# A change to a kernel

A Trainium2 kernel in raw Bass. Each change is traced through the code before it is run; then its result is given, and at the end why.

## The inputs

From the reference program:

~~~python
D_MODEL = 1024
BATCH = 1
SEQ = 512
DEPTH = 2
LRU_WIDTH = D_MODEL
LRU_BLOCKS = 8
LRU_BLOCK_W = LRU_WIDTH // LRU_BLOCKS
CONV_W = 4
LRU_C = 8.0
MLA_HEADS = 8
QK_NOPE = 128
QK_ROPE = 64
QK_HEAD = QK_NOPE + QK_ROPE
V_HEAD = D_MODEL // MLA_HEADS
Q_RANK = 256
KV_RANK = 128
ROPE_THETA = 10000.0
Q_BLOCK = 128
D_FF = -(-8 * D_MODEL // (3 * 256)) * 256
EPS = 1e-6
D_IN = LRU_WIDTH + Q_RANK + KV_RANK + QK_ROPE + 2 * D_MODEL
IN_SPLIT_POINTS = (LRU_WIDTH,
                   LRU_WIDTH + Q_RANK,
                   LRU_WIDTH + Q_RANK + KV_RANK,
                   LRU_WIDTH + Q_RANK + KV_RANK + QK_ROPE,
                   LRU_WIDTH + Q_RANK + KV_RANK + QK_ROPE + D_MODEL)
DEPTH_2 = 1
D_MIX = D_MODEL
MLSTM_WIDTH = D_MIX // 2
MLSTM_HEADS = 4
MLSTM_HEAD_DIM = MLSTM_WIDTH // MLSTM_HEADS
MLSTM_CHUNK = 64
CONV_WIDTH = 4
POOL_WIDTH = D_MIX - MLSTM_WIDTH
POOL_WINDOWS = (2, 4, 8, 16)
POOL_GROUPS = len(POOL_WINDOWS)
N_EXPERTS = 32
TOP_K = 4
def setup_inputs(seed=0):
    out = dict(first_inputs(seed))
    for name, value in second_inputs(seed + 1).items():
        if name != "x":
            out[name + "_2"] = value
    return out
def setup_inputs(seed=0):
    import zlib
    import numpy as np
    out = dict(_drawn_inputs(seed))
    spreads = {}
    factors = {'lru_ba': 8.0,
     'lru_bx': 4.388,
     'q_norm_g': 8.0,
     'kv_norm_g': 5.631,
     'ig_b_2': 64.0,
     'b_gate_2': 8.0,
     'b_up_2': 24.771,
     'b_down_2': 8.0,
     'head_norm_g_2': 2.855}
    for name, (base, spread) in spreads.items():
        noise = np.random.default_rng([zlib.crc32(name.encode()), seed]).standard_normal(out[name].shape)
        drawn = base * np.exp(spread * noise) if base else spread * noise
        out[name] = __import__('jax').numpy.asarray(drawn.astype(out[name].dtype))
    for name, factor in factors.items():
        out[name] = (out[name] * factor).astype(out[name].dtype)
    return out
~~~

## The kernel

This version passes the check below. Parts that the changes do not touch are left out, as marked.

~~~python
from contextlib import ExitStack
import numpy as np
import concourse.bass as bass
from concourse import mybir
F32 = mybir.dt.float32
F32R = mybir.dt.float32r
BF16 = mybir.dt.bfloat16
I32 = mybir.dt.int32
U32 = mybir.dt.uint32
ACT = mybir.ActivationFunctionType
ALU = mybir.AluOpType
AX = mybir.AxisListType
P = 128
D = 1024
S = 512
KD = D // P
# ... lines 17 to 19 left out
NOPE, ROPE = 128, 64
QR, KVR = 256, 128
DFF = 2816
NF = DFF // P // 2
# ... lines 24 to 28 left out
KB = 1024
# ... lines 30 to 40 left out
RAW_SLOTS, W_SLOTS = 4, 3
SLOT = 2048
class Signals:
    def __init__(self, nc, ctx, names, at):
        self.sem = {n: ctx.enter_context(nc.semaphore(n)) for n in names.split()}
        self.count = {n: 0 for n in self.sem}
        self.at, self.known = at, dict(at)
    def inc(self, name, number=None, also=(), n=1):
        self.count[name] += n
        for key in [(name, number), *also]:
            self.at[key] = (name, self.count[name])
        return self.sem[name], n
    def event(self, name, number=None):
        sem, value = self.known[name, number] if self.known else (next(iter(self.sem)), 1)
        return self.sem[sem], value
# ... lines 56 to 65 left out
    for half in range(2):
# ... lines 67 to 76 left out
    for kind, i, _ in W_CHUNKS:
# ... lines 78 to 83 left out
def split3(pe, out, lhi, llo, rhi, rlo, start, stop):
    pe.matmul(out, lhi, rhi, start=start, stop=False)
    pe.matmul(out, lhi, rlo, start=False, stop=False)
    return pe.matmul(out, llo, rhi, start=False, stop=stop)
# ... lines 88 to 108 left out
def layer_loads(sp, l, sg, m, W):
# ... lines 110 to 118 left out
    for n, (kind, i, _) in enumerate(CHUNKS):
# ... lines 120 to 122 left out
        raw = m["RAW"][:, slot, :]
# ... lines 124 to 126 left out
        elif kind in ("lru", "q", "ga", "gb"):
# ... lines 128 to 148 left out
        else:
            half, j = divmod(i, KD)
# ... lines 151 to 160 left out
def layer_act(act, sg, m, b, chunks=None):
# ... lines 162 to 213 left out
    for n, (kind, i, _) in enumerate(W_CHUNKS):
# ... lines 215 to 295 left out
    for q in range(2 * NF):
        half, j = divmod(q, NF)
# ... lines 298 to 308 left out
def layer_dve(v, sg, m, b):
# ... lines 310 to 312 left out
    def ada():
# ... lines 314 to 317 left out
        acc, raw = m["acc"][:, i % 2, :], m["RAW"][:, c % RAW_SLOTS, :]
# ... lines 319 to 415 left out
    for n, (kind, i, _) in enumerate(W_CHUNKS):
# ... lines 417 to 487 left out
            v.scalar_tensor_tensor(m["to"][:], m["tgb"][:, h, :], 1.0, b[7][:], ALU.add, ALU.mult).then_inc(*sg.inc("step_dve"))
# ... lines 489 to 502 left out
    def residual(kind, i, count, gain, also=()):
# ... lines 504 to 513 left out
    for q in range(2 * NF):
        half, j = divmod(q, NF)
# ... lines 516 to 534 left out
def layer_pe(pe, sg, m, b):
# ... lines 536 to 595 left out
    for kind, i in (("ga", 2), ("ga", 3), ("gb", 0), ("gb", 1), ("gb", 2), ("gb", 3)):
# ... lines 597 to 603 left out
        ins = split3(pe, out[:], m["ckvh"][:, tok], m["ckvl"][:, tok], ukv_hi[:, c:c + 512], ukv_lo[:, c:c + 512], True, True)
# ... lines 605 to 608 left out
    for h in range(-2, HEADS):
# ... lines 610 to 622 left out
        if h + 2 < HEADS:
# ... lines 624 to 640 left out
            ins.then_inc(*sg.inc("pe_step", also=[("kn_acc", a), *([("w_used", W_INDEX["uq", 0])] if a == 3 else []), *([("w_used", W_INDEX["uq", 1]), ("w_used", W_INDEX["ukv", 0])] if a == 7 else [])]))
# ... lines 642 to 670 left out
    for half in range(2):
        for j in range(NF):
            dense("fi", half * NF + j)
        for j in range(KD):
# ... lines 675 to 678 left out
            pe.wait_ge(*sg.event("ffl", half * NF + NF - 1))
# ... lines 680 to 682 left out
            ins.then_inc(*sg.inc("pe_step", also=[("acc", g), ("w_used", n)]))
START_SIGNALS = """st_x st_k st_c st_pos st_dve st_xt st_ev st_sin"""
def start_program(engine, who, sg, m, b, W):
# ... lines 686 to 692 left out
    if who == "dve":
# ... lines 694 to 714 left out
        v.tensor_scalar(k, a, float(np.pi), -2 * float(np.pi), ALU.is_gt, ALU.mult).then_inc(*sg.inc("st_dve"))
# ... lines 716 to 738 left out
def tensors(nc, ctx):
    m = {}
    def at(name, kib, shape, dtype=F32):
        m[name] = nc.alloc_sbuf_tensor_at(name, [shape[0], *shape[1:]], dtype, offset=BASE + int(kib * KB))
# ... lines 743 to 782 left out
    at("posi", 160, [P, S], I32)
# ... lines 784 to 791 left out
    up = lambda size: (size + 31) // 32 * 32
    o = up(int(202.125 * KB) + K_KEPT * 4)
    mix_tensors(at, o)
    moe_tensors(at)
    for name, n, dt in (("vec", NVEC, F32), ("mod", 48, F32), ("acc", 512, F32), ("idb", P, BF16), ("maskb", P, BF16),
# ... lines 797 to 799 left out
        at(name, o / KB, shape, dt)
        o += up(n * (2 if dt == BF16 else 4))
    assert BASE + o <= 229368, o
    return m
BASE = 16512
def program(nc, W, at, phases=("layers", "mix", "moe")):
    with ExitStack() as ctx:
        m = tensors(nc, ctx)
        b = [ctx.enter_context(nc.psum_tensor(f"bank{i}", [P, 512], F32)) for i in range(8)]
        start = Signals(nc, ctx, START_SIGNALS, at.setdefault("start", {}))
        layer = Signals(nc, ctx, LAYER_SIGNALS, at.setdefault("layer", {}))
        mix = Signals(nc, ctx, MIX_SIGNALS, at.setdefault("mix", {}))
        route = Signals(nc, ctx, ROUTE_SIGNALS, at.setdefault("route", {}))
# ... lines 813 to 819 stand in the diff
        done = ctx.enter_context(nc.semaphore("written"))
        after_mix = (DEPTH if layers else 0) + 2
        block = ctx.enter_context(nc.Block())
        def phase_end(eng, n):
            eng.drain().then_inc(arrived, 1)
            eng.wait_ge(go, n)
        def gather(sp):
            sp.wait_ge(arrived, 4)
            sp.sem_clear(arrived)
            sp.nop().then_inc(go, 1)
        def blocks(eng, who):
            eng.wait_ge(*route.event("bei"))
            return eng.value_load(m["bei"][0:1, NB:NB + 1], min_val=1, max_val=MAXB)
        def zero_results(pool, first, count):
            with pool.Fori(0, count) as i:
                rows = W["ybuf"][bass.ds((first + i) * P, P), :].rearrange("p (n d) -> p n d", d=P)
                zero = m["zero"][:].rearrange("p (o d) -> p o d", o=1).broadcast_to([P, KD, P])
                pool.dma_start(rows, zero).then_inc(zeroed, 16)
        def phases_of(eng, who, layer_part, moe_part):
            if who != "pool":
                start_program(eng, who, start, m, b, W)
            else:
                eng.memset(m["zero"][:], 0.0)
            phase_end(eng, 1)
            if layers:
                with eng.Fori(0, DEPTH) as l:
# ... lines 846 to 852 stand in the diff
            phase_end(eng, after_mix)
            if experts:
                route_program(eng, who, route, m, b, W, moe)
                moe_part(eng, blocks(eng, who))
                phase_end(eng, after_mix + 1)
                final_program(eng, who, final, m, W, moe)
        @block.sync
        def _(sp):
            start_program(sp, "sp", start, m, b, W)
            gather(sp)
            if layers:
                with sp.Fori(0, DEPTH) as l:
# ... lines 865 to 869 left out
                    sp.nop().then_inc(go, 1)
# ... lines 871 to 894 left out
def constants():
# ... lines 896 to 901 left out
    half = ROPE // 2
# ... lines 903 to 921 left out
    for at, name in ((V2_FIN, "final_norm_g"), (V2_N1, "norm1_g_2"), (V2_CW, "conv_w_2"), (V2_HN, "head_norm_g_2"),
                     (V2_PS, "pool_scale_2"), (V2_N2, "norm2_g_2")):
# ... lines 924 to 934 left out
EXPERTS, TOP = 32, 4
EPS_COL = K_E5
MAXB = S * TOP // P + EXPERTS
MIN_BLOCKS = S * TOP // P
# ... lines 939 to 954 left out
def mix_program(engine, who, sg, m, b, W):
# ... lines 956 to 959 left out
    if who == "sp":
        sp = engine
# ... lines 962 to 966 left out
        for n, (kind, i) in enumerate(MIX_CHUNKS):
# ... lines 968 to 974 left out
            sp.dma_start(m["RAW"][:, n % RAW_SLOTS, :].rearrange("p (k n) -> p k n", k=KD), src).then_inc(*sg.inc(f"mix_raw{n % RAW_SLOTS}", also=[("raw", n)], n=16))
        return
    if who == "act":
        act = engine
        fed = [0]
        def feed(upto):
            while fed[0] <= min(upto, CC - 1):
                n = fed[0]
                act.wait_ge(*sg.event("raw", n))
                if n >= W_SLOTS:
                    act.wait_ge(*sg.event("w_used", n - W_SLOTS))
                act.activation(m["WHI"][:, n % W_SLOTS, :], m["RAW"][:, n % RAW_SLOTS, :], ACT.Copy).then_inc(*sg.inc("mix_hi", n))
                fed[0] += 1
        for t in range(2):
# ... lines 989 to 996 left out
            act.activation(m["rstd"][:], b[4][:], ACT.Sqrt, bias=K[:, e:e + 1], scale=1.0 / D).then_inc(*sg.inc("mix_out_act", also=[("root", t)]))
        for k in range(KD):
            act.wait_ge(*sg.event("h", k))
            act.activation(HH[:, k, :], m["nh"][:, k % 2, :], ACT.Copy).then_inc(*sg.inc("mix_out_act", also=[("hh", k)]))
        feed(1)
        tanh_n = 0
        for n, (kind, i) in enumerate(MIX_CHUNKS):
            feed(n + 2)
            g = MIX_FIRST[kind, i]
            if kind == "qk":
                for j in range(2):
# ... lines 1008 to 1010 left out
                    act.activation(m["xpad"][:, j, 3:3 + S], b[(g + j) % 4][:], ACT.Copy).then_inc(*sg.inc("mix_free_act", also=[("free", g + j)]))
                for j in range(2):
# ... lines 1013 to 1015 left out
                    act.activation(m["stm"][:, j, :], m["qk"][:, 2 * i + j, :], ACT.Tanh, scale=0.5).then_inc(*sg.inc("mix_out_act", also=[("qkt", 2 * i + j)]))
            elif kind == "v":
                for j in range(4):
                    act.wait_ge(*sg.event("acc", g + j))
                    act.activation(m["v2"][:, j, i * 256:(i + 1) * 256], b[(g + j) % 4][:, 0:256], ACT.Copy).then_inc(*sg.inc("mix_free_act", also=[("free", g + j)]))
                if i == 0:
                    act.wait_ge(*sg.event("row_abs"))
                    act.activation(m["row"][0:4, 2, :], m["row"][0:4, 1, :], ACT.Exp, scale=-1.0).then_inc(*sg.inc("mix_out_act", also=[("row_exp", None)]))
                else:
                    act.wait_ge(*sg.event("row_m"))
                    act.activation(m["row"][0:4, 2, :], m["row"][0:4, 1, :], ACT.Exp, scale=-1.0).then_inc(*sg.inc("mix_out_act", also=[("row_em", None)]))
            elif kind == "o":
                for j in range(2):
                    act.wait_ge(*sg.event("acc", g + j))
                    act.activation(m["tho"][:, 2 * i + j, :], b[(g + j) % 4][:], ACT.Tanh, scale=0.5).then_inc(*sg.inc("mix_free_act", also=[("free", g + j)]))
            elif kind == "u":
                for j in range(2):
# ... lines 1033 to 1035 left out
                    act.activation(m["upad"][:, j, 16:16 + S], b[(g + j) % 4][:], ACT.Copy).then_inc(*sg.inc("mix_free_act", also=[("free", g + j), ("u", 2 * i + j)]))
                if i:
                    break
        for j in range(4):
            act.wait_ge(*sg.event("yp", j))
            act.activation(HH[:, 4 + j, :], m["yp"][:, j, :], ACT.Copy).then_inc(*sg.inc("mix_out_act", also=[("yph", j)]))
# ... lines 1042 to 1053 left out
        for h in range(MH):
            act.wait_ge(*sg.event("var", h))
            act.activation(m["hr"][:, h, :], b[h][:], ACT.Sqrt, bias=K[:, K_E5:K_E5 + 1], scale=1.0 / MD).then_inc(*sg.inc("mix_out_act", also=[("hroot", h)]))
        for h in range(MH):
            act.wait_ge(*sg.event("ym", h))
            act.activation(HH[:, h, :], m["hm"][:, h, :], ACT.Copy).then_inc(*sg.inc("mix_out_act", also=[("ymh", h)]))
        for i in range(4):
            feed(MIX_AT["out", i] + 2)
    if who == "dve":
        v = engine
        fed = [0]
        def feed(upto):
            while fed[0] <= min(upto, CC - 1):
                n = fed[0]
                v.wait_ge(*sg.event("mix_hi", n))
                v.tensor_tensor(m["WLO"][:, n % W_SLOTS, :], m["RAW"][:, n % RAW_SLOTS, :], f(m["WHI"])[:, n % W_SLOTS, :],
                                        ALU.subtract).then_inc(*sg.inc("mix_used", n, also=[("w", n)]))
# ... lines 1071 to 1093 left out
        for n, (kind, i) in enumerate(MIX_CHUNKS):
# ... lines 1095 to 1122 left out
            elif kind == "v" and i == 0:
# ... lines 1124 to 1135 left out
                v.tensor_tensor(row(0), row(0), row(4), ALU.subtract).then_inc(*sg.inc("mix_dve"))
# ... lines 1137 to 1144 left out
            elif kind == "u":
# ... lines 1146 to 1149 left out
                for j in range(2):
# ... lines 1151 to 1168 left out
                    v.tensor_tensor(pl[:, 0:w], pl[:, 0:w], u[:, 16:16 + w], ALU.subtract).then_inc(*sg.inc("mix_out_dve", also=[("pooled", gi)]))
# ... lines 1170 to 1173 left out
        for j in range(4):
            v.wait_ge(*sg.event("yp", j))
            v.wait_ge(*sg.event("yph", j))
            v.tensor_tensor(HL[:, 4 + j, :], m["yp"][:, j, :], f(HH)[:, 4 + j, :], ALU.subtract).then_inc(*sg.inc("mix_out_dve", also=[("ypl", j)]))
# ... lines 1178 to 1212 left out
        for h in range(MH):
            v.wait_ge(*sg.event("ym", h))
            v.wait_ge(*sg.event("ymh", h))
            v.tensor_tensor(HL[:, h, :], m["hm"][:, h, :], f(HH)[:, h, :], ALU.subtract).then_inc(*sg.inc("mix_out_dve", also=[("yml", h)]))
# ... lines 1217 to 1223 left out
    if who == "pe":
# ... lines 1225 to 1237 left out
        for n, (kind, i) in enumerate(MIX_CHUNKS):
# ... lines 1239 to 1243 left out
            for j in range(MIX_GROUPS[kind]):
# ... lines 1245 to 1253 left out
                ins.then_inc(*sg.inc("mix_pe", also=[("acc", g + j), *([("w_used", n)] if j == MIX_GROUPS[kind] - 1 else [])]))
# ... lines 1255 to 1269 left out
def mlstm_pe(pe, m, b, sg, one):
# ... lines 1271 to 1279 left out
    for h in range(MH):
        sel = m["sel4"][0:4, h * P:(h + 1) * P]
# ... lines 1282 to 1284 left out
        pe.matmul(b[0][:], sel, m["row"][0:4, 5, :], start=True, stop=True).then_inc(*sg.inc("mix_pe", also=[("nmb", h)]))
# ... lines 1286 to 1312 left out
    ins = pe.matmul(b[5][:, s * P:S], one, pm, start=(s == 0), stop=(s == 3))
    if s == 3:
        ins.then_inc(*sg.inc("mix_pe", also=[("numden", h)]))
def mix_tensors(at, tail):
# ... lines 1317 to 1332 left out
    for name, shape in (("vec2", [P, NV2]), ("tri", [P, P]), ("inv", [P, 16]), ("gcol", [P, 16]), ("sel4", [4, MH * P])):
        at(name, o / KB, shape)
        size = 4
        for n in shape[1:]:
            size *= n
        o += (size + 31) // 32 * 32
    return o
ROUTE_SIGNALS = """ro_small ro_bias ro_act ro_dve ro_pe ro_pool ro_store ro_step"""
NB = MAXB + 1
# ... lines 1342 to 1348 stand in the diff
        return self.known.get(("total", sem), ("", 1))[1]
    def close(self):
        for sem, count in self.count.items():
            self.at["total", sem] = (sem, count)
    def event(self, name, number=None, loop=None, back=0):
        if not self.known:
            return self.sem["mo_pe"], loop + 1
        sem, value = self.known[name, number]
        total = self.total(sem)
        return self.sem[sem], loop * total + (value + total * ((sem in MOE_SEEDED) - back))
def route_program(engine, who, sg, m, b, W, mo):
# ... lines 1360 to 1362 left out
    if who == "sp":
        sp = engine
        for dst, src in ((m["wr"][:], W["w_router_2"][0].rearrange("(k p) e -> p k e", p=P)),
                         (m["brow"][:], W["b_router_2"]),
                         (m["lt"][:], W["consts"][:, K_LT:K_LT + P]), (m["i32"][:], W["consts"][:, K_I32:K_I32 + EXPERTS]),
                         (m["i48"][:], W["consts"][:, K_I48:K_I48 + NB + 1]), (m["i128"][:], W["consts"][:, K_I128:K_I128 + P])):
            sp.dma_start(dst, src).then_inc(*sg.inc("ro_small", also=[("rsmall", None)], n=16))
        for j in range(3):
            for i, name in enumerate(("b_gate_2", "b_up_2", "b_down_2")):
                sp.dma_start(m["bf"][32 * j:32 * j + 32, i * D:(i + 1) * D], W[name][0]).then_inc(*sg.inc("ro_bias", also=[("bias", None)], n=16))
        for t in range(NT):
            sp.wait_ge(*sg.event("evac", 2 * t + 1))
            sp.dma_start(W["h2tok"][t * P:(t + 1) * P, :], m["h2t"][:, t, :]).then_inc(*sg.inc("ro_store", also=[("stored", None)], n=16))
        sp.wait_ge(*sg.event("bei"))
        return
    if who == "act":
        act = engine
        for k in range(KD):
            if k >= 2:
                act.wait_ge(*sg.event("sq_used", k - 2))
            act.activation(m["sqm"][:, k % 2, :], X[:, k, :], ACT.Square).then_inc(*sg.inc("ro_act", k, also=[("sq", k)]))
        act.wait_ge(*sg.event("stat"))
        act.activation(m["rstdm"][:], b[4][:], ACT.Sqrt, bias=K[:, K_E5:K_E5 + 1], scale=1.0 / D).then_inc(*sg.inc("ro_act", "root", also=[("root", None)]))
        for g in range(16):
            act.wait_ge(*sg.event("tg", g))
            dst = m["h2t" if g < 8 else "x2t"][:, g % 8 // 2, (g % 2) * 512:(g % 2 + 1) * 512]
            act.activation(dst, b[g % 4][:], ACT.Copy).then_inc(*sg.inc("ro_act", ("evac", g), also=[("evac", g)]))
            if g == 7:
                act.wait_ge(*sg.event("nmx"))
                for t in range(NT):
# ... lines 1393 to 1398 stand in the diff
        v.reciprocal(m["rstdm"][:], m["rstdm"][:]).then_inc(*sg.inc("ro_step"))
        v.wait_ge(*sg.last("ro_step"))
        for k in range(KD):
            v.scalar_tensor_tensor(m["h2T"][:, k, :], X[:, k, :], vec[:, V2_N2 + k:V2_N2 + k + 1], m["rstdm"][:],
                                        ALU.mult, ALU.mult).then_inc(*sg.inc("ro_dve", also=[("h2", k)]))
        v.wait_ge(*sg.event("logits"))
        L, mx, mi = m["L"], m["mxm"], m["mi"]
        v.tensor_copy(L[:], b[5][:, 0:P]).then_inc(*sg.inc("ro_step"))
        v.wait_ge(*sg.last("ro_step"))
        for t in range(NT):
            ins = v.max(mx[:, 8 * t:8 * t + 8], L[:, 32 * t:32 * t + 32])
        ins.then_inc(*sg.inc("ro_step"))
        v.wait_ge(*sg.last("ro_step"))
        for t in range(NT):
            v.max_index(mi[:, 8 * t:8 * t + 8], mx[:, 8 * t:8 * t + 8], L[:, 32 * t:32 * t + 32])
# ... lines 1414 to 1418 left out
        oh = m["oh"]
        for k in range(TOP):
            for t in range(NT):
                ins = v.tensor_scalar(oh[:, k, t * 32:t * 32 + 32], m["i32"][:], m["mif"][:, 8 * t + k:8 * t + k + 1], None, ALU.is_equal)
        ins.then_inc(*sg.inc("ro_step"))
        v.wait_ge(*sg.last("ro_step"))
        v.tensor_tensor(m["M"][:], oh[:, 0, :], oh[:, 1, :], ALU.add).then_inc(*sg.inc("ro_step"))
        v.wait_ge(*sg.last("ro_step"))
        v.tensor_tensor(m["M"][:], m["M"][:], oh[:, 2, :], ALU.add).then_inc(*sg.inc("ro_step"))
        v.wait_ge(*sg.last("ro_step"))
        v.tensor_tensor(m["M"][:], m["M"][:], oh[:, 3, :], ALU.add).then_inc(*sg.inc("ro_dve", also=[("M", None)]))
        v.wait_ge(*sg.event("ranks"))
        cnt, nb, incl, excl, be = m["cnt"][:], m["nb"][:], m["incl"][:], m["excl"][:], m["bef"][:]
        rk, rb, sr, pr = m["rk"][:], m["rb"][:], m["sr"][:], m["pr"][:]
        v.tensor_copy(rk, b[6][:, 0:P])
# ... lines 1434 to 1437 left out
        for j in range(1, NT):
            v.scalar_tensor_tensor(nb, cnt, float(P * j), nb, ALU.is_gt, ALU.add).then_inc(*sg.inc("ro_step"))
# ... lines 1440 to 1442 left out
        v.tensor_scalar(be, m["i48"][:], incl[:, 0:1], None, ALU.is_ge).then_inc(*sg.inc("ro_step"))
        v.wait_ge(*sg.last("ro_step"))
        for e in range(1, EXPERTS):
            v.scalar_tensor_tensor(be, m["i48"][:], incl[:, e:e + 1], be, ALU.is_ge, ALU.add).then_inc(*sg.inc("ro_step"))
            v.wait_ge(*sg.last("ro_step"))
# ... lines 1448 to 1453 stand in the diff
        v.tensor_scalar(rb, rk, float(P), None, ALU.is_ge).then_inc(*sg.inc("ro_step"))
        v.wait_ge(*sg.last("ro_step"))
        for j in range(2, NT):
            v.scalar_tensor_tensor(rb, rk, float(P * j), rb, ALU.is_ge, ALU.add).then_inc(*sg.inc("ro_step"))
            v.wait_ge(*sg.last("ro_step"))
        v.scalar_tensor_tensor(rk, rb, -float(P), rk, ALU.mult, ALU.add).then_inc(*sg.inc("ro_step"))
        v.wait_ge(*sg.last("ro_step"))
        for t in range(NT):
            ins = v.tensor_tensor(sr[:, t * 32:t * 32 + 32], rb[:, t * 32:t * 32 + 32], excl, ALU.add)
        ins.then_inc(*sg.inc("ro_step"))
        v.wait_ge(*sg.last("ro_step"))
        for k in range(TOP):
            for src, dst in ((sr, "bk"), (rk, "pk")):
                v.tensor_tensor(pr, oh[:, k, :], src, ALU.mult).then_inc(*sg.inc("ro_step"))
                v.wait_ge(*sg.last("ro_step"))
                v.tensor_reduce(m[dst][:, 4 * k:4 * k + 4], pr.rearrange("p (t e) -> p t e", e=32), AX.X, ALU.add).then_inc(*sg.inc("ro_step"))
# ... lines 1470 to 1476 stand in the diff
                v.wait_ge(*sg.event("ohp_used", n - 2))
            v.tensor_scalar(m["ohp"][:, n % 2, :], m["i128"][:], m["pk"][:, n:n + 1], None, ALU.is_equal)
            v.tensor_scalar(m["ohb"][:, n % 2, :], m["i48"][:], m["bk"][:, n:n + 1], vec[:, V2_TOK + t:V2_TOK + t + 1],
                                 ALU.is_equal, ALU.mult).then_inc(*sg.inc("ro_dve", also=[("ohp", n)]))
        v.wait_ge(*sg.event("tokens"))
        v.tensor_copy(m["tokcol"][:], b[7][:, 0:NB + 1]).then_inc(*sg.inc("ro_dve", also=[("tokcol", None)]))
# ... lines 1483 to 1485 left out
        for t in range(NT):
            v.tensor_scalar(m["gates"][:, 4 * t:4 * t + 4], m["gates"][:, 4 * t:4 * t + 4], m["gs"][:, t:t + 1], None, ALU.mult)
        v.wait_ge(*sg.event("bp"))
        v.tensor_scalar(m["pmb"][:], one[0:96, :], vec[0:96, V2_PM:V2_PM + 1], None, ALU.mult).then_inc(*sg.inc("ro_step"))
# ... lines 1490 to 1497 stand in the diff
        pe.nop().then_inc(mo.sem["mo_pe"], mo.total("mo_pe"))
        for k in range(KD):
            pe.wait_ge(*sg.event("sq", k))
            ins = pe.matmul(b[4][:], one, m["sqm"][:, k % 2, :], start=(k == 0), stop=(k == KD - 1))
            ins.then_inc(*sg.inc("ro_pe", also=[("sq_used", k), *([("stat", None)] if k == KD - 1 else [])]))
        pe.wait_ge(*sg.event("rsmall"))
        for t in range(NT):
            o = b[5][:, t * 32:t * 32 + 32]
            pe.matmul(o, one[0:1, :], m["brow"][:], start=True, stop=False)
# ... lines 1507 to 1521 left out
        pe.wait_ge(*sg.event("M"))
        M = lambda t: m["M"][:, t * 32:t * 32 + 32]
        for t in range(NT):
            o = b[6][:, t * 32:t * 32 + 32]
            for u in range(t):
                pe.matmul(o, one, M(u), start=(u == 0), stop=False)
# ... lines 1528 to 1533 left out
        for n in range(16):
            pe.wait_ge(*sg.event("ohp", n))
            ins = pe.matmul(b[7][:, 0:NB + 1], m["ohp"][:, n % 2, :], m["ohb"][:, n % 2, :], start=(n == 0), stop=(n == 15))
            ins.then_inc(*sg.inc("ro_pe", also=[("ohp_used", n), *([("tokens", None)] if n == 15 else [])]))
# ... lines 1538 to 1540 left out
        for half in range(2):
            for j in range(4):
                ins = pe.transpose(b[7 - half][:, j * P:(j + 1) * P], m["xg"][:, (4 * half + j) * P:(4 * half + j + 1) * P], ident)
            ins.then_inc(*sg.inc("ro_pe", also=[("tx0", half)]))
        pe.wait_ge(*sg.event("bp"))
    if who == "pool":
        pool = engine
        bf, br, bp = m["bf"], m["br"], m["bp"]
        pool.wait_ge(*sg.event("bias"))
        pool.tensor_copy(bp[:], bf[:]).then_inc(*sg.inc("ro_pool", also=[("bp", None)]))
        pool.wait_ge(*sg.last("ro_pool"))
        pool.tensor_tensor(br[:], bf[:], bp[:], ALU.subtract).then_inc(*sg.inc("ro_pool", also=[("bp", None)]))
        pool.wait_ge(*sg.last("ro_pool"))
        pool.tensor_copy(bp[32:64, :], br[32:64, :])
        pool.tensor_copy(bp[64:96, :], br[64:96, :]).then_inc(*sg.inc("ro_pool", also=[("bp", None)]))
        pool.wait_ge(*sg.last("ro_pool"))
        pool.tensor_tensor(br[64:96, :], br[64:96, :], bp[64:96, :], ALU.subtract).then_inc(*sg.inc("ro_pool", also=[("bp", None)]))
        pool.wait_ge(*sg.last("ro_pool"))
        pool.tensor_copy(bp[64:96, :], br[64:96, :]).then_inc(*sg.inc("ro_pool", also=[("bp", None)]))
        pool.wait_ge(*sg.last("ro_pool"))
        pool.wait_ge(*sg.event("tokcol"))
        pool.wait_ge(*sg.event("stored"))
        pool.wait_ge(*sg.event("tg", 15))
        pool.indirect_dma_start(m["xg"][:], None, W["h2tok"][:, :],
                                bass.IndirectOffsetOnAxis(m["tokcol"][:, 0:1], 0)).then_inc(mo.sem["mo_x"], 16)
        pool.wait_ge(mo.sem["mo_x"], 16)
        pool.nop().then_inc(*sg.inc("ro_pool", "x0", also=[("x0", None)]))
        pool.wait_ge(*sg.event("tx0", 1))
# ... lines 1569 to 1603 stand in the diff
            v.scalar_tensor_tensor(uc, uc, 1.0, gc, ALU.add, ALU.mult).then_inc(*sg.inc("mo_dve", also=[("up", f)]))
# ... lines 1605 to 1660 stand in the diff
        pool.sem_clear(sg.sem["mo_idx"])
FINAL_SIGNALS = "fi_g0 fi_g1 fi_g2 fi_g3  fi_dve fi_act fi_out fi_step"
def final_program(engine, who, sg, m, W, mo):
    if who == "sp":
        for t in range(NT):
# ... lines 1666 to 1668 left out
    if who == "pool":
        for t in range(NT):
            for k in range(TOP):
                engine.indirect_dma_start(m["fy"][:, 4 * t + k, :], None, W["ybuf"][:, :],
                                                  bass.IndirectOffsetOnAxis(m["dest"][:, 4 * k + t:4 * k + t + 1], 0)).then_inc(*sg.inc(f"fi_g{t}", also=[("fy", t)], n=16))
    if who == "dve":
# ... lines 1675 to 1680 left out
        v.wait_ge(mo.sem["mo_gain"], 16)
        for t in range(NT):
            x = m["x2t"][:, t, :]
            v.wait_ge(*sg.event("fy", t))
            for k in range(TOP):
                ins = v.scalar_tensor_tensor(x, m["fy"][:, 4 * t + k, :], m["gates"][:, 4 * t + k:4 * t + k + 1], x, ALU.mult, ALU.add)
                if k < TOP - 1:
# ... lines 1688 to 1693 left out
    if who == "act":
        for t in range(NT):
# ... lines 1696 to 1698 left out
            engine.activation(m["fs"][:, t:t + 1], m["fs"][:, t:t + 1], ACT.Sqrt, bias=m["K"][:, K_E5:K_E5 + 1], scale=1.0 / D).then_inc(*sg.inc("fi_act", ("root", t), also=[("root", t)]))
SWIGLU_LIMIT, SWIGLU_ALPHA = 7.0, 1.702
def moe_tensors(at):
    at("x2t", 16, [P, NT, D])
    at("h2T", 32, [P, KD, S])
    at("sqm", 48, [P, 2, S])
    at("h2t", 48, [P, NT, D])
# ... lines 1706 to 1719 stand in the diff
        for name, shape, *dt in names:
            at(name, o / KB, shape, *dt)
            size = 4
# ... lines 1723 to 1738 stand in the diff
    at("fq", 184, [P, 2, D])
AS_THEY_ARE = ["x", "positions", "w_ada", "w_in", "lru_wa", "lru_wx", "w_uq", "w_ukv", "w_out", "w_ffn_in", "w_ffn_out",
               "w_in_2", "w_out_2", "pool_w_2", "w_router_2", "b_router_2", "w_gate_2", "b_gate_2", "w_up_2", "b_up_2",
               "w_down_2", "b_down_2", "normf_g_2"]
def kernel(**inputs):
# ... lines 1744 to 1750 left out
    at = {}
    for _ in range(2):
        nc = _bacc.Bacc("TRN2", target_bir_lowering=False, num_devices=1)
        W = {n: nc.dram_tensor(n, a.shape, mybir.dt.from_np(a.dtype), kind="ExternalInput").ap() for n, a in arrays.items()}
        W["out"] = nc.dram_tensor("out", (1, S, D), F32, kind="ExternalOutput").ap()
# ... lines 1756 to 1758 left out
~~~

## The check

Each version is built for the chip and then run in the instruction-level simulator with its race detector on. The run must end, and the outputs must be finite and agree with the reference within bounds. A version can fail by a data race, a semaphore race, a deadlock, NaN or inf, wrong values, a read of memory that it has not written, or a refusal by the build. The simulator fills memory that was never written with NaN and refuses most reads of bytes that still belong to an earlier tile.

## Change 1, to the kernel above

~~~diff
--- before.py
+++ after.py
@@ -813,7 +813,7 @@
         moe = LoopSignals(nc, ctx, MOE_SIGNALS, at.setdefault("moe", {}))
         final = Signals(nc, ctx, FINAL_SIGNALS, at.setdefault("final", {}))
         W = dict(W, h2tok=nc.dram_tensor("h2_by_token", (S, D), F32).ap(),
-                 ybuf=nc.dram_tensor("expert_results", (MAXB * P, D), F32).ap())
+                 ybuf=nc.dram_tensor("expert_results", ((MAXB + 1) * P, D), F32).ap())
         arrived, go = [ctx.enter_context(nc.semaphore(n)) for n in ("arrived", "go")]
         zeroed = ctx.enter_context(nc.semaphore("zeroed"))
         layers, mixes, experts = ["layers" in phases, "mix" in phases, "moe" in phases]
@@ -846,7 +846,7 @@
                     layer_part(eng)
                     phase_end(eng, l + 2)
             if who == "pool":
-                zero_results(eng, MIN_BLOCKS, MAXB - MIN_BLOCKS)
+                zero_results(eng, MIN_BLOCKS + 1, MAXB - MIN_BLOCKS)
                 eng.wait_ge(zeroed, (MAXB - MIN_BLOCKS) * 16)
             elif mixes:
                 mix_program(eng, who, mix, m, b, W)
@@ -1342,7 +1342,7 @@
 MOE_SLOTS = 12
 MOE_CHUNKS = [(w, f, a) for f in range(2) for w in ("gate", "up") for a in range(2)] + \
              [("down", 0, 0), ("down", 1, 0), ("down", 0, 1), ("down", 1, 1)]
-MOE_SIGNALS = "mo_gain mo_act mo_dve mo_pe mo_idx mo_x mo_y " + " ".join(f"mo_raw{c}" for c in range(MOE_SLOTS))
+MOE_SIGNALS = "mo_gain mo_last mo_act mo_dve mo_pe mo_idx mo_x mo_y " + " ".join(f"mo_raw{c}" for c in range(MOE_SLOTS))
 MOE_SEEDED = ("mo_act", "mo_dve", "mo_pe", "mo_x", "mo_y")
 class LoopSignals(Signals):
     def total(self, sem):
@@ -1393,6 +1393,10 @@
                     ins = act.activation(m["gates"][:, 4 * t:4 * t + 4], m["mxm"][:, 8 * t:8 * t + 4], ACT.Exp,
                                          bias=m["nmx"][:, t:t + 1], accum_out=m["gs"][:, t:t + 1])
                 ins.then_inc(*sg.inc("ro_act", "gexp", also=[("gexp", None)]))
+        for half in range(2):
+            act.wait_ge(*sg.event("tx0", half))
+            act.activation(m["xTh"][:, 4 * half:4 * half + 4, :], b[7 - half][:], ACT.Copy).then_inc(*sg.inc("ro_act", also=[("x0h", half)]))
+        act.drain().then_inc(mo.sem["mo_act"], mo.total("mo_act"))
     if who == "dve":
         v = engine
         v.wait_ge(*sg.event("root"))
@@ -1448,6 +1452,8 @@
         v.tensor_scalar(be, be, float(EXPERTS - 1), None, ALU.min).then_inc(*sg.inc("ro_step"))
         v.wait_ge(*sg.last("ro_step"))
         v.tensor_copy(m["bei"][:, 0:NB], be[0:1, 0:NB])
+        v.memset(m["fresh"][:, 0:1], 1)
+        v.tensor_tensor(m["fresh"][:, 1:NB], be[0:1, 1:NB], be[0:1, 0:NB - 1], ALU.not_equal)
         v.tensor_copy(m["bei"][:, NB:NB + 1], incl[0:1, 31:32]).then_inc(*sg.inc("ro_dve", also=[("bei", None)]))
         v.tensor_tensor(excl, incl, nb, ALU.subtract).then_inc(*sg.inc("ro_step"))
         v.wait_ge(*sg.last("ro_step"))
@@ -1470,7 +1476,7 @@
                 v.wait_ge(*sg.last("ro_step"))
         v.scalar_tensor_tensor(m["df"][:], m["bk"][:], float(P), m["pk"][:], ALU.mult, ALU.add).then_inc(*sg.inc("ro_step"))
         v.wait_ge(*sg.last("ro_step"))
-        v.tensor_copy(m["dest"][:], m["df"][:])
+        v.tensor_scalar(m["dest"][:], m["df"][:], float(P), None, ALU.add)
         for n in range(16):
             t = n % 4
             if n >= 2:
@@ -1490,8 +1496,9 @@
         v.wait_ge(*sg.last("ro_step"))
         v.tensor_scalar(m["sel"][:], m["pmb"][:], m["bef"][0:96, 0:1], None, ALU.is_equal)
         for half in range(2):
-            v.wait_ge(*sg.event("tx0", half))
-            v.tensor_copy(m["xT"][:, 4 * half:4 * half + 4, :], b[7 - half][:])
+            v.wait_ge(*sg.event("x0h", half))
+            v.tensor_tensor(m["xTl"][:, 4 * half:4 * half + 4, :], b[7 - half][:].rearrange("p (k n) -> p k n", k=4),
+                            m["xTh"][:, 4 * half:4 * half + 4, :].bitcast(F32), ALU.subtract)
         v.drain().then_inc(mo.sem["mo_dve"], mo.total("mo_dve"))
     if who == "pe":
         pe = engine
@@ -1569,35 +1576,70 @@
 def moe_sp(sp, sg, m, W, count):
     with sp.Fori(0, count) as b:
         e = sp.value_load(m["bei"][0:1, bass.ds(b, 1)], min_val=0, max_val=EXPERTS - 1)
-        for c, (kind, f, a) in enumerate(MOE_CHUNKS):
-            w = W[f"w_{kind}_2"][0][e].rearrange("(k p) n -> p k n", p=P)
-            sp.wait_ge(*sg.event("used", c, loop=b, back=1))
-            sp.dma_start(m["ring"][:, c, :].rearrange("p (k n) -> p k n", k=4),
-                                 w[:, 4 * a:4 * a + 4, f * 512:(f + 1) * 512]).then_inc(*sg.inc(f"mo_raw{c}", also=[("raw", c)], n=16))
-    sp.wait_ge(sg.sem["mo_y"], count * 16 + 16)
+        fresh = sp.value_load(m["fresh"][0:1, bass.ds(b, 1)], min_val=0, max_val=1)
+        with sp.If(fresh == 1):
+            for c, (kind, f, a) in enumerate(MOE_CHUNKS):
+                w = W[f"w_{kind}_2"][0][e].rearrange("(k p) n -> p k n", p=P)
+                sp.wait_ge(*sg.event("raw_used", c, loop=b, back=1))
+                sp.dma_start(m["ring"][:, c, :].rearrange("p (k n) -> p k n", k=4),
+                             w[:, 4 * a:4 * a + 4, f * 512:(f + 1) * 512]).then_inc(*sg.inc(f"mo_raw{c}", also=[("raw", c)], n=16))
+        with sp.If(fresh == 0):
+            for c in range(MOE_SLOTS):
+                sp.nop().then_inc(sg.sem[f"mo_raw{c}"], 16)
+    sp.wait_ge(sg.sem["mo_y"], count * 16 + 32)
     sp.dma_start(m["gf"][:], W["normf_g_2"].rearrange("(o d) -> o d", o=1).broadcast_to([P, D])).then_inc(sg.sem["mo_gain"], 16)
 def moe_act(act, sg, m, b, W, count):
-    act.nop().then_inc(sg.sem["mo_act"], sg.total("mo_act"))
     act.nop().then_inc(sg.sem["mo_y"], 16)
     with act.Fori(0, count) as i:
-        for f in range(2):
+        def high(c):
+            act.wait_ge(*sg.event("raw", c, loop=i))
+            act.wait_ge(*sg.event("w_used", (c - 3) % MOE_SLOTS, loop=i, back=int(c < 3)))
+            act.activation(m["mhi"][:, c % 3, :], m["ring"][:, c, :], ACT.Copy).then_inc(*sg.inc("mo_act", also=[("high", c)]))
+        def gate(f):
             act.wait_ge(*sg.event("gc", f, loop=i))
-            act.activation(m["th"][:, f, :], m["gc"][:, f, :], ACT.Tanh, scale=SWIGLU_ALPHA / 2).then_inc(*sg.inc("mo_act", also=[("th", f)]))
-        for f in range(2):
+            act.activation(m["th"][:], m["gc"][:], ACT.Tanh, scale=SWIGLU_ALPHA / 2).then_inc(*sg.inc("mo_act", also=[("th", f)]))
+        def turned(f):
             act.wait_ge(*sg.event("th_t", f, loop=i))
-            act.activation(m["hT"][:, 4 * f:4 * f + 4, :], b[6][:], ACT.Copy, scale=0.5).then_inc(*sg.inc("mo_act", also=[("hT", f)]))
-        act.wait_ge(*sg.event("stored", loop=i, back=1))
+            act.activation(m["hTh"][:, 4 * f:4 * f + 4, :], b[6][:], ACT.Copy, scale=0.5).then_inc(*sg.inc("mo_act", also=[("hTh", f)]))
+        def tokens(half):
+            act.wait_ge(*sg.event("tx", half, loop=i))
+            act.activation(m["xTh"][:, 4 * half:4 * half + 4, :], b[7][:], ACT.Copy).then_inc(*sg.inc("mo_act", also=[("xTh", half)]))
+        for c in range(3):
+            high(c)
         for o in range(2):
-            act.wait_ge(*sg.event("y", o, loop=i))
+            act.wait_ge(*sg.event("y", o, loop=i, back=1))
             act.activation(m["ysb"][:, o * 512:(o + 1) * 512], b[4 + o][:], ACT.Copy).then_inc(*sg.inc("mo_act", also=[("ycopy", o)]))
         act.wait_ge(*sg.event("ycopy", 1, loop=i))
         act.dma_start(W["ybuf"][bass.ds(i * P, P), :], m["ysb"][:]).then_inc(*sg.inc("mo_y", also=[("stored", None)], n=16))
+        high(3)
+        gate(0)
+        for c in range(4, 9):
+            high(c)
+        gate(1)
+        turned(0)
+        high(9)
+        high(10)
+        tokens(0)
+        high(11)
+        turned(1)
+        tokens(1)
+    for o in range(2):
+        act.wait_ge(*sg.event("y", o, loop=count, back=1))
+        act.activation(m["ysb"][:, o * 512:(o + 1) * 512], b[4 + o][:], ACT.Copy).then_inc(sg.sem["mo_last"], 1)
+    act.wait_ge(sg.sem["mo_last"], 2)
+    act.dma_start(W["ybuf"][bass.ds(count * P, P), :], m["ysb"][:]).then_inc(sg.sem["mo_y"], 16)
 def moe_dve(v, sg, m, b, count):
+    f32 = lambda t: t.bitcast(F32)
     with v.Fori(0, count) as i:
-        for f in range(2):
-            gc, uc, th, hh = [m[n][:, f, :] for n in ("gc", "uc", "th", "hh")]
+        def low(c):
+            v.wait_ge(*sg.event("high", c, loop=i))
+            v.tensor_tensor(m["mlo"][:, c % 3, :], m["ring"][:, c, :], f32(m["mhi"])[:, c % 3, :],
+                            ALU.subtract).then_inc(*sg.inc("mo_dve", also=[("raw_used", c), ("low", c)]))
+        def gate(f):
             v.wait_ge(*sg.event("g", f, loop=i))
-            v.tensor_scalar(gc, b[2 * f][:], SWIGLU_LIMIT, None, ALU.min).then_inc(*sg.inc("mo_dve", also=[("gc", f)]))
+            v.tensor_scalar(m["gc"][:], b[2 * f][:], SWIGLU_LIMIT, None, ALU.min).then_inc(*sg.inc("mo_dve", also=[("gc", f)]))
+        def hidden(f):
+            gc, uc, th, hh = m["gc"][:], m["uc"][:], m["th"][:], m["hh"][:, f, :]
             v.wait_ge(*sg.event("u", f, loop=i))
             v.tensor_scalar(uc, b[2 * f + 1][:], SWIGLU_LIMIT, -SWIGLU_LIMIT, ALU.min, ALU.max).then_inc(*sg.inc("mo_dve", also=[("uc", f)]))
             v.wait_ge(*sg.event("uc", f, loop=i))
@@ -1605,56 +1647,89 @@
             v.wait_ge(*sg.event("up", f, loop=i))
             v.wait_ge(*sg.event("th", f, loop=i))
             v.scalar_tensor_tensor(hh, th, 1.0, uc, ALU.add, ALU.mult).then_inc(*sg.inc("mo_dve", also=[("hh", f)]))
-        for half in range(2):
-            v.wait_ge(*sg.event("tx", half, loop=i))
-            v.tensor_copy(m["xT"][:, 4 * half:4 * half + 4, :], b[7][:]).then_inc(*sg.inc("mo_dve", also=[("xT", half)]))
-        v.wait_ge(*sg.event("used", 9, loop=i))
-        v.tensor_scalar(m["sel"][:], m["pmb"][:], m["bef"][0:96, bass.ds(i + 1, 1)], None, ALU.is_equal).then_inc(*sg.inc("mo_dve", also=[("sel", None)]))
+        def turned(f):
+            v.wait_ge(*sg.event("hTh", f, loop=i))
+            v.scalar_tensor_tensor(m["hTl"][:, 4 * f:4 * f + 4, :], b[6][:].rearrange("p (k n) -> p k n", k=4), 0.5, f32(m["hTh"])[:, 4 * f:4 * f + 4, :],
+                                   ALU.mult, ALU.subtract).then_inc(*sg.inc("mo_dve", also=[("hT", f)]))
+        def tokens(half):
+            v.wait_ge(*sg.event("xTh", half, loop=i))
+            v.tensor_tensor(m["xTl"][:, 4 * half:4 * half + 4, :], b[7][:].rearrange("p (k n) -> p k n", k=4), f32(m["xTh"])[:, 4 * half:4 * half + 4, :],
+                            ALU.subtract).then_inc(*sg.inc("mo_dve", also=[("xT", half)]))
+        for c in range(4):
+            low(c)
+        gate(0)
+        low(4)
+        low(5)
+        hidden(0)
+        low(6)
+        low(7)
+        gate(1)
+        low(8)
+        turned(0)
+        low(9)
+        hidden(1)
+        low(10)
+        tokens(0)
+        low(11)
+        turned(1)
+        tokens(1)
+        v.wait_ge(*sg.event("bias_used", None, loop=i))
+        v.tensor_scalar(m["sel"][:], m["pmb"][:], m["bef"][0:96, bass.ds(i + 1, 1)], None,
+                        ALU.is_equal).then_inc(*sg.inc("mo_dve", also=[("sel", None)]))
 def moe_pe(pe, sg, m, b, count):
     ident = m["K"][:, K_ID:K_ID + P]
     with pe.Fori(0, count) as i:
-        def chunk(c, out, x, *keys):
+        def chunk(c, out, xh, xl, *keys):
             kind, f, a = MOE_CHUNKS[c]
             if a == 0:
-                pe.matmul(out, m["sel"][:], m["bp"][:, {"gate": 0, "up": D, "down": 2 * D}[kind] + f * 512:][:, 0:512],
-                          start=True, stop=False)
-            pe.wait_ge(*sg.event("raw", c, loop=i))
+                ins = pe.matmul(out, m["sel"][:], m["bp"][:, {"gate": 0, "up": D, "down": 2 * D}[kind] + f * 512:][:, 0:512],
+                                start=True, stop=False)
+                if c == 9:
+                    ins.then_inc(*sg.inc("mo_pe", also=[("bias_used", None)]))
+            pe.wait_ge(*sg.event("low", c, loop=i))
             for k in range(4):
-                ins = pe.matmul(out, x[:, 4 * a + k, :], m["ring"][:, c, k * 512:(k + 1) * 512], start=False, stop=(a == 1 and k == 3))
-            ins.then_inc(*sg.inc("mo_pe", also=[("used", c), *keys]))
+                w = slice(k * 512, (k + 1) * 512)
+                ins = split3(pe, out, xh[:, 4 * a + k, :], xl[:, 4 * a + k, :], m["mhi"][:, c % 3, w], m["mlo"][:, c % 3, w],
+                             False, a == 1 and k == 3)
+            ins.then_inc(*sg.inc("mo_pe", also=[("w_used", c), *keys]))
         def turn(out, src, *keys):
             for k in range(4):
                 ins = pe.transpose(out[:, k * P:(k + 1) * P], src[:, k * P:(k + 1) * P], ident)
             ins.then_inc(*sg.inc("mo_pe", also=[*keys]))
         pe.wait_ge(*sg.event("sel", loop=i, back=1))
         pe.wait_ge(*sg.event("xT", 1, loop=i, back=1))
-        for f in range(2):
-            pe.wait_ge(*sg.event("gc", f, loop=i, back=1))
-            chunk(4 * f, b[2 * f][:], m["xT"])
-            chunk(4 * f + 1, b[2 * f][:], m["xT"], ("g", f))
-            pe.wait_ge(*sg.event("uc", f, loop=i, back=1))
-            chunk(4 * f + 2, b[2 * f + 1][:], m["xT"])
-            chunk(4 * f + 3, b[2 * f + 1][:], m["xT"], ("u", f))
+        x, h = (m["xTh"], m["xTl"]), (m["hTh"], m["hTl"])
+        pe.wait_ge(*sg.event("gc", 0, loop=i, back=1))
+        chunk(0, b[0][:], *x)
+        chunk(1, b[0][:], *x, ("g", 0))
+        pe.wait_ge(*sg.event("uc", 0, loop=i, back=1))
+        chunk(2, b[1][:], *x)
+        chunk(3, b[1][:], *x, ("u", 0))
+        pe.wait_ge(*sg.event("gc", 1, loop=i, back=1))
+        chunk(4, b[2][:], *x)
+        chunk(5, b[2][:], *x, ("g", 1))
         pe.wait_ge(*sg.event("hh", 0, loop=i))
         pe.wait_ge(*sg.event("hT", 1, loop=i, back=1))
         turn(b[6], m["hh"][:, 0, :], ("th_t", 0))
+        pe.wait_ge(*sg.event("uc", 1, loop=i, back=1))
+        chunk(6, b[3][:], *x)
+        chunk(7, b[3][:], *x, ("u", 1))
         pe.wait_ge(*sg.event("gathered", loop=i))
         turn(b[7], m["xg"][:, 0:512], ("tx", 0))
-        pe.wait_ge(*sg.event("ycopy", 0, loop=i, back=1))
+        pe.wait_ge(*sg.event("ycopy", 1, loop=i))
         pe.wait_ge(*sg.event("hT", 0, loop=i))
-        chunk(8, b[4][:], m["hT"])
-        pe.wait_ge(*sg.event("ycopy", 1, loop=i, back=1))
-        chunk(9, b[5][:], m["hT"])
+        chunk(8, b[4][:], *h)
+        chunk(9, b[5][:], *h)
         pe.wait_ge(*sg.event("hh", 1, loop=i))
         turn(b[6], m["hh"][:, 1, :], ("th_t", 1))
         pe.wait_ge(*sg.event("xT", 0, loop=i))
         turn(b[7], m["xg"][:, 512:1024], ("tx", 1))
         pe.wait_ge(*sg.event("hT", 1, loop=i))
-        chunk(10, b[4][:], m["hT"], ("y", 0))
-        chunk(11, b[5][:], m["hT"], ("y", 1))
+        chunk(10, b[4][:], *h, ("y", 0))
+        chunk(11, b[5][:], *h, ("y", 1))
 def moe_pool(pool, sg, m, W, count):
     with pool.Fori(0, count) as i:
-        pool.wait_ge(*sg.event("tx", 1, loop=i, back=1))
+        pool.wait_ge(*sg.event("stored", loop=i))
         pool.tensor_copy(m["idx"][:], m["tokcol"][:, bass.ds(i + 1, 1)]).then_inc(sg.sem["mo_idx"], 1)
         pool.wait_ge(sg.sem["mo_idx"], 1)
         pool.indirect_dma_start(m["xg"][:], None, W["h2tok"][:, :], bass.IndirectOffsetOnAxis(m["idx"][:, 0:1], 0)).then_inc(*sg.inc("mo_x", also=[("gathered", None)], n=16))
@@ -1706,14 +1781,14 @@
     at("wr", 60, [P, KD, EXPERTS])
     at("bf", 64, [96, 3 * D])
     at("br", 76, [96, 3 * D])
-    at("bp", 88, [96, 3 * D], BF16)
-    for base, names in ((94, (("oh", [P, TOP, P]), ("L", [P, P]), ("M", [P, P]), ("sr", [P, P]), ("pr", [P, P]), ("rk", [P, P]),
+    at("bp", 94, [96, 3 * D], BF16)
+    for base, names in ((88, (("oh", [P, TOP, P]), ("L", [P, P]), ("M", [P, P]), ("sr", [P, P]), ("pr", [P, P]), ("rk", [P, P]),
                               ("rb", [P, P]), ("i128", [P, P]), ("lt", [P, P]))),
                         (196, (("rstdm", [P, S]),)),
                         (198, (("mxm", [P, 32]), ("mi", [P, 32], U32), ("mif", [P, 32]), ("nmx", [P, 4]), ("gs", [P, 4]),
                                ("pk", [P, 16]), ("bk", [P, 16]), ("df", [P, 16]), ("dest", [P, 16], U32), ("gates", [P, 16]),
                                ("cnt", [P, 32]), ("nb", [P, 32]), ("incl", [P, 32]), ("excl", [P, 32]), ("i32", [P, 32]),
-                               ("bef", [P, NB + 1]), ("bei", [1, NB + 1], I32), ("i48", [P, NB + 1]), ("brow", [1, 32]),
+                               ("bef", [P, NB + 1]), ("bei", [1, NB + 1], I32), ("fresh", [1, NB + 1], I32), ("i48", [P, NB + 1]), ("brow", [1, 32]),
                                ("ohp", [P, 2, P]), ("ohb", [P, 2, NB + 1]), ("tokcol", [P, NB + 1], U32), ("idx", [P, 1], U32),
                                ("fs", [P, 4])))):
         o = base * KB
@@ -1723,16 +1798,22 @@
             for n in shape[1:]:
                 size *= n
             o += (size + 31) // 32 * 32
-        assert o <= {94: 100, 196: 198, 198: 202.125}[base] * KB, (base, o / KB)
+        assert o <= {88: 94, 196: 198, 198: 202.125}[base] * KB, (base, o / KB)
     at("ring", 100, [P, MOE_SLOTS, SLOT])
     at("xg", 0, [P, D])
-    at("xT", 4, [P, KD, P])
-    at("hT", 8, [P, KD, P])
-    at("ysb", 12, [P, D])
-    for n, name in enumerate(("gc", "th", "uc", "hh")):
-        at(name, 32 + 4 * n, [P, 2, S])
-    at("sel", 64, [96, P], BF16)
-    at("pmb", 65, [96, P], BF16)
+    at("ysb", 0, [P, D])
+    at("xTh", 4, [P, KD, P], F32R)
+    at("xTl", 8, [P, KD, P], F32R)
+    at("hTh", 12, [P, KD, P], F32R)
+    at("hTl", 32, [P, KD, P], F32R)
+    at("gc", 36, [P, S])
+    at("th", 38, [P, S])
+    at("uc", 40, [P, S])
+    at("hh", 42, [P, 2, S])
+    at("mhi", 46, [P, 3, SLOT], F32R)
+    at("mlo", 70, [P, 3, SLOT], F32R)
+    at("sel", 196, [96, P], BF16)
+    at("pmb", 196.5, [96, P], BF16)
     at("fy", 100, [P, 16, D])
     at("gf", 48, [P, D])
     at("ot", 168, [P, NT, D])
~~~

### Trace

**Step 1. The hunks, in order.**
- `ybuf` grows to 49*128 rows (`MAXB` = 16+32 = 48). Zeroing starts at block 17, still 32 blocks.
- `mo_last` is new.
- Route act copies banks 7 and 6 to `xTh` and seeds `mo_act`.
- Route DVE writes `fresh`, adds 128 to `dest`, and writes `xTl`.
- `moe_sp` loads the ring only if `fresh == 1`; otherwise nops add 16 to each `mo_raw{c}`.
- `moe_act`, `moe_dve`, `moe_pe` use split operands in 3 slots (`mhi`, `mlo`). Block i-1 is stored in trip i, and the last one after the loop.
- `moe_pool` waits for `stored`.
- The layout changes: `ysb` shares 0..4 KiB with `xg`; `bp`, `oh` and others, `sel`, `pmb` move.

**Step 2. Space.** `oh` is 2048 B and the eight others are 512 B each: 6144 B, ending at 94. `bp` is 3072*2 = 6144 B, 94..100. `mhi` is 24 KiB, 46..70, and `mlo` 70..94. `ring` is 96 KiB, 100..196. In the 198 group: three tensors of 128, two of 32, five of 64, five of 128, four of 224 (with `fresh`), `brow` 128, `ohp` 1024, `ohb` 416, `tokcol` 224, two of 32. The sum is 4160 against 4224 allowed, so the assertion holds. `pmb` and `sel` fit in the 2 KiB of `rstdm`, whose last printed reads on DVE precede them.

**Step 3. Result rows.** Trip 0 stores junk in rows 0..127; trip i stores block i-1 at block row i; the tail stores block count-1 at row `count`, at most 48. `dest` plus 128 matches. Rows of blocks 17..48 are zeroed, and count is at least 16. The junk read of banks 4 and 5 in trip 0 reaches no gathered row.

**Step 4. Could the first `mhi` write hit live `h2t` or `bf`?** Route act first waits on `tx0`. PE's transposes read the gathered `xg`, and pool gathers only after `stored` and its own `bp` chain. Slots 46..70 are therefore free. `mlo` covers `bf`, `br`, `oh`; `low(0)` waits on `high(0)`, behind the same events. `xTh`, `xTl`, `hTh` cover 4..16, and pool waited on `("tg", 15)` before x0.

**Step 5. `xg` and `ysb` share bytes.** Act writes `ysb` in trip i+1 after `("y", o)` of trip i, carried by chunks 10 and 11, which PE issues after both `xg` turns. Pool refills `xg` after `wait_ge(*sg.event("stored", loop=i))`: value 16, plus seed 16, plus 16i, which is the full count. The next `ysb` write is behind that gather through `gathered` and `y`. After the loop, `y` with `loop=count, back=1` asks count*total+value, exactly the last block. SP's `count*16 + 32` is seed 16, count stores and the tail store.

**Step 6. Can the engines block each other?** Act `high(0..2)` uses seeded `w_used` 9..11; `high(3)` needs chunk 0. PE chunk 1 gives `g`; DVE, after `low(3)`, gives `gc`; act gives `th`. PE chunks 4 and 5 need only `low(4)`, `low(5)`, which precede `hidden(0)`. `high(8)` needs chunk 5. `turned(0)` needs the turn issued before chunk 6. `high(11)` needs chunk 8, which needs `hT` 0 and `ycopy` 1, both earlier on their engines. `hh` 1 needs chunk 7; `xT` 0 precedes `low(11)`. No cycle appears, in trip 0 or a middle trip.

**Step 7. Split slots and banks.** `high(c)` waits on `w_used` c-3, and that chunk waited on `low(c-3)`, so `mhi[c % 3]` has no reader left. Bank 6 is read by act, then by DVE after `hTh`, and rewritten after `hT`. Bank 7 follows the same order through `xTh` and `xT`. `gc` and `th`, now single, are ordered by `hidden(0)` waiting on `th` before `gate(1)`. `sel` changes after `bias_used`, the last bias matmul (chunk 9, a = 0).

**Step 8. New operands.** DVE subtracts an SBUF value from one PSUM input, which is within the one-PSUM-input limit. `fresh` is written on DVE before the `bei` copy that signals SP, and VectorE's queue is FIFO. Its indices run to count-1, at most 47, within the 49 written.

**Step 9. Does each `raw` wait still mean the load landed?** In the loading branch of trip b, SP waits `raw_used` of trip b-1, issues the DMA on `mo_raw{c}` plus 16, and never waits for completion. If trip b+1 has `fresh == 0`, this runs at once:
`sp.nop().then_inc(sg.sem[f"mo_raw{c}"], 16)`
with no wait on `raw_used` and none on the DMA. Act's wait in trip b is for 16(b+1).

**Step 10. Numbers.** Let blocks 0 and 1 be one expert. In trip 0 SP issues 12 DMAs, leaves the first `If`, loads `fresh[1] = 0`, and adds 16 to `mo_raw11`. The semaphore can read 16 while chunk 11's DMA is in flight; the Trainium skill's DMA page puts a fixed cost of about 2 µs on each, mostly receipt. `act.wait_ge(*sg.event("raw", 11, loop=0))` asks for 16 and is met by the nop. Partial DMA counts can mix with the nop's 16 as well. That page warns of a like case: when two DMAs in flight share one semaphore, a wait may pass before the data has landed, since only the full count of the earlier DMA means completion.

**Step 11. Does something else order them?** In the old loop each new increment stood behind `used` of the previous trip, hence behind the `raw` wait. The new else branch drops that wait. Act's own program order gives it no tie to the DMA's completion. Act may in practice reach chunk 11 late enough for right values, but the wait is ambiguous, and the `ring` read behind it is unordered with the DMA write.

**Step 12. Is the branch taken?** `fresh` is 0 when neighbouring blocks share an expert, that is, when an expert has more than 128 of the 2048 assignments (mean 64). The printed lines do not give the counts. Some skew among 32 experts is plausible, not proven. If no expert exceeds 128, the branch never runs within `count`.

**Step 13. Weighing.** Layout, rows, bank order and engine order close. The one fault is the unguarded nop increment, which arises on every schedule once any expert fills two blocks. A wait met by either the nop or the DMA comes first; the unordered `ring` read follows from it. The forecast is a semaphore race, with a pass possible only if the routing never repeats an expert.

Verdict before the run: it fails with a semaphore race (chance of passing: 20 in 100).

### Result

The version failed with a semaphore race.

~~~text
SemaphoreRace: SP (I-1094) increments semaphore 168:mo_raw0 from 64 to 80 and is not ordered after Activation (I-10216)'s wait for it >= 64, which can be met by SP (I-1033) (incremented it to 64) and also by this update: on hardware the wait may pass after either.
~~~

## Trying a fix

Steps 9 to 11 found this fault. The wait for `mo_raw0` >= 64 is act's `("raw", 0)` with `loop=3`; I-1094, from 64 to 80, is likely the next trip's nop under `fresh == 0`. That branch needs the per-slot `raw_used` wait of the loading branch.

~~~diff
--- before.py
+++ after.py
@@ -1586,4 +1586,5 @@
         with sp.If(fresh == 0):
             for c in range(MOE_SLOTS):
+                sp.wait_ge(*sg.event("raw_used", c, loop=b, back=1))
                 sp.nop().then_inc(sg.sem[f"mo_raw{c}"], 16)
     sp.wait_ge(sg.sem["mo_y"], count * 16 + 32)
~~~

The nop of trip b+1 now follows `low(c)` of trip b, which follows `high(c)` and therefore act's `raw` wait. Counts stay at 16 per slot and trip, in either branch. The seed in `mo_dve` meets the wait in trip 0, and no engine work of trip b needs the nop of trip b+1, so no cycle arises. What remains is a fault elsewhere in the new layout or the split operands, hidden by the early stop. Chance of passing: 85 in 100.

The patched version passed the check.

The run confirms the `raw_used` wait as the cure: each nop now follows act's counted wait, through `high(c)` and `low(c)`. The patched version was not run on a chip. The conditional load stays. SP gives up running ahead through skipped trips; the next load was held by the same wait anyway. A wait on `("high", c)` with `back=1` would also order the nop; it was not tried. That I-1094 is the nop was called likely. The printed code settles it: only the load and the nop increment `mo_raw0`, and the load waits on `raw_used` and so follows act's wait.

## Why change 1 failed

By the settled rule for a wait for at least a count, a further increment is safe if it is ordered after the wait, or after the increments that the wait counted. The nop was ordered after neither. Before the change every trip loaded, and `used` of the previous trip stood in front of each DMA.

A chip can be harmed. When the previous trip loaded, the nop's 16 can complete the count while that DMA is still landing, and `high(c)` then reads a stale `ring`. The DMA page of the Trainium skill warns of the like case, in which a second DMA in flight on one semaphore fills an earlier transfer's count. That stale read was not run.

The trace in hindsight. The forecast of a semaphore race was right. Step 9 decided it, by finding the nop without a `raw_used` wait, and step 11 named the protection that was lost. Step 10 used chunk 11 and blocks 0 and 1 as its example; the report shows the same mechanism on chunk 0 in later trips. The doubt in step 12, whether any expert fills two blocks, is settled as far as the runs go: the patched version differs only in the branch for `fresh == 0`, and the race is gone.

To carry over. When a loop's load becomes conditional and the skipping branch bumps the same semaphore to keep the count, check that this bump is ordered after the previous trip's wait on that semaphore, or after the increments that this wait counted.
